# Two-layer transformer trunk with two attention kinds and a seven-product feed-forward

A Trainium2 kernel in Tile, and a series of changes to it. Each change is traced through the code, then its result is given.

Each layer runs attention and then a squared-ReLU feed-forward, whose two products are done by a seven-product block scheme over four groups. Weights arrive by DMA, are split into `whi`/`wlo` pairs on the scalar and vector engines, and each product with a weight is three matmuls summed in PSUM. `opening` builds the quarters of `T_hi`/`T_lo` from `hxs`, which lie in the 32 KiB pool `at` (`ap_`). The buffers that stay open take about 180 of the 224 KiB of a partition, so the pools `ff` and `ro`, 36 KiB together, are opened in the space of `at` once `actx` has closed it. `line` chains the ops passed to it, per engine, in code order; data and slot waits are generated, and a slot is released only after every access of its earlier tile.

## The inputs

The reference program's inputs, by name, type and shape:

~~~text
x: float32 [1, 512, 1024]
w_in: float32 [2, 1024, 3072]
w_o: float32 [2, 1024, 1024]
attn_norm: float32 [2, 1024]
subln_norm: float32 [2, 128]
lam_q1: float32 [2, 64]
lam_k1: float32 [2, 64]
lam_q2: float32 [2, 64]
lam_k2: float32 [2, 64]
mlp_norm: float32 [2, 1024]
w_ff1: float32 [2, 1024, 4096]
w_ff2: float32 [2, 4096, 1024]
final_norm: float32 [1024]
~~~

## The kernel

This version passes the check below. Parts that the changes do not touch are left out, as marked.

~~~python
import math
from contextlib import ExitStack
import concourse.bass as bass
import concourse.tile as tile
from concourse import mybir
from concourse.masks import make_identity
from concourse._compat import with_exitstack
F32 = mybir.dt.float32
F32R = mybir.dt.float32r
BF16 = mybir.dt.bfloat16
AF = mybir.ActivationFunctionType
ALU = mybir.AluOpType
AX = mybir.AxisListType
PSUM = bass.MemoryType.PSUM
P = 128
S = 512
D = 1024
L = 2
FF = 4096
KC = D // P
FC = FF // P
GROUPS = 4
GP = FC // GROUPS // 2
EPS = 1e-6
SCALE = 0.125
NEG = -1.0e30
MMC = 0.000422
M256 = 0.114
ORDER = ("d0", "d1", "w0", "d2", "d3", "s0", "w1", "s1", "u0", "s2", "s3", "u1")
LAG2, LAG3, KSB = 2, 3, 7
MTB = 1
TB = 4
WARM = 10
RA, RB = (21, 20), (32, 31)
MAN = ()
_CTX = {}
DLY_R, DLY_D, DLY_S = 3.5, 8.0, 6.0
TAIL, ATT, DENSE, CAP = 6.0, 52.3, 147.5, 0.1
FORMS = ("11", "21", "x1", "22", "x2", "x3", "x4")
SIDE = {"11": 0, "x4": 1, "21": 2, "x3": 3, "x1": 4, "x2": 5, "22": 6}
HOME = {"11": 0, "21": 1, "x1": 0, "22": 2, "x2": 0, "x3": 1, "x4": 0}
TAPS = {"11": ("r", 1, 0), "21": ("s", 1, 0), "x1": ("t", 0, 1), "22": ("t", 1, 1),
        "x2": ("r", 1, 1), "x3": ("r", 0, 1), "x4": ("r", 0, 0)}
CAME = (4, 5, 6, 7, 0, 1, 2, 3)
QUADS = ("11", "12", "22", "21")
HALVES = ("1", "2", "5", "6", "7", "3", "4")
LAYS = (("5", 1), ("6", 0), ("6", 1), ("7", 0))
FSLOT = {"11": 1, "21": 3, "x1": 4, "22": 3, "x2": 1, "x3": 0, "x4": 2}
SBQ, SBK, SBV, DFQ, DFK, DFV = (i * 512 for i in range(6))
def _unit_list():
    units = []
    def qk(l, cq, ck, b):
        units.append(("p", l, cq + b * P))
        units.append(("p", l, ck + b * P))
    for l in range(L):
# ... lines 56 to 68 left out
        for g in range(GROUPS):
# ... lines 70 to 72 left out
            for form in FORMS:
                for c in range(GP // 2):
                    units.append(("f", l, g, form, c))
    return units
_UNITS = _unit_list()
_AT = {u: i for i, u in enumerate(_UNITS)}
_RING = [i for i, u in enumerate(_UNITS) if u[0] not in "fq"]
_SLOT = {u: n for n, u in enumerate(_RING)}
_QUAD = [(l, g, q, c) for l in range(L) for g in range(GROUPS) for c in range(GP // 2) for q in QUADS]
class _Weights:
    def __init__(self, nc, dram, rawp, splp):
        self.nc, self.dram, self.rawp = nc, dram, rawp
        self.loaded = self.split = self.used = self.turn = 0
        self.raw, self.tiles, self.home, self.then = {}, {}, {}, {}
        self.depth = 3
        self.cap = sum(_UNITS[i][1] == 0 for i in _RING)
        self.pools = [splp]
        self.stop, self.gate = len(_UNITS), None
        self.owner = {}
    def load(self, n):
        while self.loaded < min(n, self.cap):
            i = _RING[self.loaded]
            t = self.rawp.tile([P, 1024], F32, tag="raw", name=f"raw{i}")
            self.nc.sync.dma_start(t, self.dram[self.loaded])
            self.raw[i] = t
            self.loaded += 1
    def split_part(self, i, a, b):
        nc = self.nc
        if i not in self.tiles and i in self.home:
            self.tiles[i] = self.home[i]
        if i not in self.tiles:
            k = self.spot(i)
            self.owner[k] = i
            self.turn = k + 1
            pool = self.pools[k > 1]
            hi = pool.tile([P, 1024], F32R, tag="whi", name=f"whi{i}")
            lo = pool.tile([P, 1024], F32R, tag="wlo", name=f"wlo{i}")
            self.tiles[i] = (hi, lo)
        hi, lo = self.tiles[i]
        raw = self.raw[i]
        h = nc.scalar.activation(hi[:, a:b], raw[:, a:b], AF.Copy)
        self.last = h, nc.vector.tensor_tensor(
            out=lo[:, a:b], in0=raw[:, a:b], in1=hi[:, a:b].bitcast(F32), op=ALU.subtract)
        if _UNITS[i][0] in "fq":
            self.line(*self.last)
        if self.gate and i < self.gate[0]:
            self.gate[2](self.last[1], self.gate[1])
    def pairs(self):
        return 3 * len(self.pools) - 1
    def spot(self, i):
        n = self.pairs() if _UNITS[i][0] in "fqo" else 2
        return self.turn % n if self.turn < n else 0
    def do_split(self, n, ahead=None):
        while self.split < min(n, self.stop):
            i = self.split
            kind = _UNITS[i][0]
            if ahead is not None and i > ahead and self.owner.get(self.spot(i), -1) >= ahead:
                break
            if kind not in "fq":
                self.load(_SLOT[i] + 1)
            self.split_part(i, 0, 1024)
            self.split += 1
            if kind not in "fq":
                self.load(_SLOT[i] + self.depth)
            for fn in self.then.pop(i, ()):
                fn()
    def next(self, kind, less=0):
        i = self.used
        assert _UNITS[i][0] in kind
        self.used += 1
        if i > 0:
            self.do_split(i + self.pairs() - less, i)
        while len(self.pools) == 1 and 3 < i < self.split < i + 4 and (
                self.split in self.home or self.owner.get(self.spot(self.split), -1) < i):
            if self.split >= self.stop:
                break
            self.do_split(self.split + 1)
        return self.tiles.pop(i)
@with_exitstack
def trunk(ctx, tc, xT, w, w1, w2, gains, gfin, lamv, cos, sin, out):
    nc = tc.nc
    cp = ctx.enter_context(tc.tile_pool(name="cp", bufs=1))
    wraw = ctx.enter_context(tc.tile_pool(name="wraw", bufs=3))
    wspl = ctx.enter_context(tc.tile_pool(name="wspl", bufs=2))
    edge_pool = ctx.enter_context(tc.tile_pool(name="edge", bufs=1, side="right"))
    edge_pool.tile([P, 120], F32, tag="lead2", name="lead2")
    ps = ctx.enter_context(tc.tile_pool(name="ps", bufs=2, space=PSUM))
    banks = {"t": 2, "mm": 2, "s": 3, "o": 1}
    turn = [0]
    def bank(tag, name):
        if tag == "any":
            tag = ("mm", "s", "s", "mm", "s")[turn[0] % 5]
            turn[0] += 1
        return ps.tile([P, 512], F32, tag=tag, name=name, bufs=banks[tag])
    if MAN:
        ctx.enter_context(tc.manual_schedule(engines={getattr(mybir.EngineType, e) for e in MAN}))
    W = _Weights(nc, w, wraw, wspl)
    cp.tile([P, 96], F32, tag="lead", name="lead")
    x = cp.tile([P, KC, S], F32, tag="x", name="x")
    h_hi = cp.tile([P, KC, S], F32R, tag="h_hi", name="h_hi")
    h_lo = cp.tile([P, KC, S], F32R, tag="h_lo", name="h_lo")
    ssq = cp.tile([P, S], F32, tag="ssq", name="ssq")
    rbc = ssq
    cs = cp.tile([P, 2, S], F32, tag="cs", name="cs")
    cos_t, sin_t = cs[:, 0, :], cs[:, 1, :]
    edge = cp.tile([P, S], F32, tag="edge", name="edge")
    ident = edge[:, 384:512]
    lam_sm = cp.tile([P, L, 2], F32, tag="lamsm", name="lam_sm")
    lam_ex = cp.tile([P, L, 2], F32, tag="lamex", name="lam_ex")
    g_all = cp.tile([P, 42], F32, tag="g", name="g_all")
    nc.scalar.dma_start(g_all, gains)
    raws = [wraw.tile([P, 1024], F32, tag="raw", name=f"raw{i}") for i in range(2)]
# ... lines 185 to 193 left out
    mhalf = cp.tile([P, 4], F32, tag="mhalf", name="mhalf")
    nc.vector.memset(mhalf, -0.5)
    nc.gpsimd.memset(edge[:, 0:384], 0.0)
    prime = cp.tile([P, 1], F32, tag="prime", name="prime")
# ... lines 198 to 202 left out
    def gcol(which, l, c):
        i = {"attn": l * 8, "mlp": 16 + l * 8, "final": 32, "sub": 40 + l}[which] + c
        return g_all[:, i : i + 1]
    nlam = cp.tile([P, L], F32, tag="nlam", name="nlam")
    gsub = cp.tile([P, L], F32, tag="gsub", name="gsub")
    rcol = cp.tile([P, 4], F32, tag="rcol", name="rcol")
    ms = cp.tile([P, 4], F32, tag="ms", name="ms")
    fin = cp.tile([P, 32], F32, tag="fin", name="fin")
    cp.tile([P, 112], F32, tag="trail", name="trail")
    def split(hi, lo, src):
        return nc.scalar.activation(hi, src, AF.Copy), nc.vector.tensor_tensor(
            out=lo, in0=src, in1=hi.bitcast(F32), op=ALU.subtract)
    def make_h(c, g):
        a = nc.scalar.activation(h_hi[:, c, :], x[:, c, :], AF.Copy, scale=g)
        return a, nc.vector.scalar_tensor_tensor(
            out=h_lo[:, c, :], in0=x[:, c, :], scalar=g, in1=h_hi[:, c, :].bitcast(F32),
            op0=ALU.mult, op1=ALU.subtract)
    def add_sq(c, first, sqt, eng=nc.gpsimd):
        if first:
            return nc.scalar.activation(ssq, x[:, c, :], AF.Square), None
        sq = sqt("sq")
        s = nc.scalar.activation(sq, x[:, c, :], AF.Square)
        return s, eng.tensor_tensor(out=ssq, in0=ssq, in1=sq, op=ALU.add)
    def behind(a, b):
        tc.add_manual_dep(a.ins, b.ins.name, mybir.DependencyInfo(
            mybir.DependencyClass.NoSync, mybir.DependencyReason.DATA), reason="order")
    line_ends = [None, None]
    def line(a=None, v=None):
        for n, op in enumerate((a, v)):
            if op is not None:
                if line_ends[n] is not None:
                    behind(op, line_ends[n])
                line_ends[n] = op
    W.line = line
    def rms_a(src, inv_n, col, name, floor=None):
        pt = bank("t", "rs_" + name)
        for j in range(4):
            nc.tensor.transpose(pt[:, j * P : (j + 1) * P], src[:, j * P : (j + 1) * P], ident)
        nc.vector.tensor_reduce(out=ms, in_=pt.rearrange("p (j f) -> p j f", j=4), axis=AX.X, op=ALU.add)
        if floor is None:
            nc.vector.tensor_scalar(out=ms, in0=ms, scalar1=inv_n, scalar2=EPS, op0=ALU.mult, op1=ALU.add)
        else:
            nc.vector.scalar_tensor_tensor(out=ms, in0=ms, scalar=inv_n, in1=floor, op0=ALU.mult, op1=ALU.add)
        nc.gpsimd.tensor_tensor(out=col, in0=ms, in1=mhalf, op=ALU.pow)
        return col
    def rms_b(bc, name, col, tag="t"):
        pb = bank(tag, "rb_" + name)
        for j in range(4):
            nc.tensor.transpose(pb[:, j * P : (j + 1) * P], col[:, j : j + 1].to_broadcast([P, P]), ident)
        nc.scalar.copy(bc, pb)
    def three(pt, a, b, first, last, onto=False):
        ah, al = a
        bh, bl = b
        nc.tensor.matmul(pt, ah, bh, start=first, stop=False, skip_group_check=onto)
        nc.tensor.matmul(pt, ah, bl, start=False, stop=False, skip_group_check=onto)
        nc.tensor.matmul(pt, al, bh, start=False, stop=last, skip_group_check=onto)
    def hpair(c):
        return h_hi[:, c, :], h_lo[:, c, :]
    def wpair(u, c, n=P):
        return u[0][:, c * n : (c + 1) * n], u[1][:, c * n : (c + 1) * n]
    def block(name, tag="mm"):
        pt = bank(tag, name)
        u = W.next("px")
        for c in range(KC):
            three(pt, wpair(u, c), hpair(c), c == 0, c == KC - 1)
            yield pt if c == KC - 1 else None
    def constants(a2):
        nc.sync.dma_start(cos_t, cos)
        nc.sync.dma_start(sin_t, sin)
        lam_in = a2.tile([P, L * 4 * 64], F32, tag="t", name="lam_in", bufs=TB)
        nc.sync.dma_start(lam_in, lamv.partition_broadcast(P))
        lam4 = lam_in.rearrange("p (l j d) -> p l j d", l=L, j=4)
        lam_pr = a2.tile([P, L, 2, 128], F32, tag="t", name="lam_pr", bufs=TB)[:, :, :, 0:64]
        for l in range(L):
            for m in range(2):
                nc.vector.tensor_mul(lam_pr[:, l, m, :], lam4[:, l, 2 * m, :], lam4[:, l, 2 * m + 1, :])
                nc.vector.tensor_reduce(out=lam_sm[:, l, m : m + 1], in_=lam_pr[:, l, m, :], axis=AX.X, op=ALU.add)
        nc.scalar.activation(lam_ex.rearrange("p l m -> p (l m)"), lam_sm.rearrange("p l m -> p (l m)"), AF.Exp)
        for l in range(L):
            li = 0.8 - 0.6 * math.exp(-0.3 * l)
            nc.vector.tensor_sub(nlam[:, l : l + 1], lam_ex[:, l, 1:2], lam_ex[:, l, 0:1])
            nc.vector.tensor_scalar_add(nlam[:, l : l + 1], nlam[:, l : l + 1], -li)
            nc.vector.tensor_scalar_mul(gsub[:, l : l + 1], gcol("sub", l, 0), 1.0 - li)
    opened_by = []
    for l in range(L):
        last = l == L - 1
        with ExitStack() as actx:
            upper = ExitStack()
            ap_ = actx.enter_context(tc.tile_pool(name=f"at{l}", bufs=1))
            av = upper.enter_context(tc.tile_pool(name=f"av{l}", bufs=1))
            a2 = upper.enter_context(tc.tile_pool(name=f"a2{l}", bufs=2, side="right"))
            a3 = upper.enter_context(tc.tile_pool(name=f"a3{l}", bufs=2, side="right"))
            md_hi = ap_.tile([P, 4, S], F32R, tag="mdh", name=f"mdh{l}")
            md_lo = ap_.tile([P, 4, S], F32R, tag="mdl", name=f"mdl{l}")
            vs = av.tile([P, 4, 8, P], F32R, tag="vs", name=f"vs{l}")
            vd_hi = ap_.tile([P, 4, 512], F32R, tag="vdh", name=f"vdh{l}")
            vd_lo = ap_.tile([P, 4, 512], F32R, tag="vdl", name=f"vdl{l}")
            ms_hi, ms_lo = vd_hi, vd_lo
            vs_all = vs.rearrange("p k b c -> p (k b c)")
            vs_parts = [vs_all[:, n * 1024 : n * 1024 + 1024] for n in range(4)]
            md_parts = [m[:, 2 * i : 2 * i + 2, :].rearrange("p e t -> p (e t)") for i in range(2) for m in (md_hi, md_lo)]
            def at_home(n, p):
                for i in range(2):
                    W.home[n + i] = p[2 * i], p[2 * i + 1]
            def tt(name):
                return a2.tile([P, S], F32, tag="t", name=name, bufs=TB)
            def parts(name):
                return a2.tile([P, 2, 2, S], F32R, tag="hl", name=name)
            if l == 0:
                for c in range(KC):
                    if c % 2 == 0:
                        for i in range(2):
                            W.split_part(i, c * P, (c + 2) * P)
                    opened = make_h(c, gcol("attn", 0, c))
                W.split = 2
                at_home(2, md_parts)
                squares = [add_sq(c, c == 0, tt, nc.vector) for c in range(KC)]
                behind(squares[0][0], opened[0])
                behind(squares[1][1], opened[1])
                for a, b in zip(squares[1:], squares):
                    behind(a[0], b[0])
                W.do_split(3)
                behind(squares[2][0], W.last[0])
                behind(squares[2][1], W.last[1])
                W.do_split(4)
                constants(a2)
                at_home(6, vs_parts)
            else:
                pts0, h = opened_by[0]
                opened_by[0] = pts0
                W.stop = len(_UNITS)
                at_home(W.used, vs_parts)
                at_home(W.used + 4, md_parts)
                for n in (1, 2):
                    W.do_split(W.used + n)
                    behind(W.last[1], h[1])
                squares = [add_sq(c, n == 0, tt, nc.vector) for n, c in enumerate(CAME)]
                for n in (0, 1):
                    behind(squares[n][n], h[n])
                for p, q in zip(squares[1:], squares):
                    behind(p[0], q[0])
                behind(squares[1][1], W.last[1])
                W.gate = W.used + 6, squares[-1][1], behind
            def values(kind, pr, tags):
                pts = [bank(tag, f"v{l}{kind}{pr}{i}") for i, tag in enumerate(tags)]
                for half in range(2):
                    u = W.next("v")
                    for tb in range(4):
                        pt = pts[tb // 2]
                        to = pt[:, tb % 2 * 256 : tb % 2 * 256 + 256]
                        hs = slice(tb * P, tb * P + P)
                        for c in range(4):
                            k = 4 * half + c
                            three(to, (h_hi[:, k, hs], h_lo[:, k, hs]), wpair(u, c, 256),
                                  k == 0 and tb % 2 == 0, k == KC - 1 and tb % 2 == 1)
                            yield 3 * M256
                        if half == 1 and tb % 2 == 1:
                            evict_v(pt, kind, pr, tb - 1)
            def evict_v(pt, kind, pr, tb0):
# ... lines 362 to 382 left out
            def defer(delay, fn):
                later.append((clock[0] + delay, fn))
                later.sort(key=lambda e: e[0])
            def stack_tiles(kind, b, which):
                nm = f"{l}{kind}{b}{which}"
                out = [a2.tile([P, 2, S], F32R, tag="st" + which, name="st" + nm)]
                if which == "k":
                    out.append(a2.tile([P, 2, S], F32R, tag="kl", name="kl" + nm))
                stacks[(kind, b, which)] = out
                return out
            def move(dst, src):
                nc.sync.dma_start(dst.bitcast(F32), src.bitcast(F32))
            def evict_s(pt, kind, b, which):
# ... lines 396 to 439 left out
            def scores(pt, st, m, i):
                wd = P * (i + 1)
                wp = max(wd, 256)
                q = st["q"][0]
                k, kl = st["k"]
                qs = slice(i * P, (i + 1) * P)
                nc.tensor.matmul(pt[:, 0:wp], q[:, m, qs], k[:, m, 0:wp], start=True, stop=False)
                nc.tensor.matmul(pt[:, 0:wp], q[:, m, qs], kl[:, m, 0:wp], start=False, stop=True)
            def s1_sb(u):
# ... lines 449 to 451 left out
                for i in (2 * half, 2 * half + 1):
# ... lines 453 to 456 left out
                    keep = a2.tile([P, S], F32, tag="ks", name="keep" + nm, bufs=KSB)
                    sig = a2.tile([P, S], F32, tag="ks", name="sig" + nm, bufs=KSB)
                    C = a3.tile([P, S + 1], F32, tag="C", name="C" + nm)
# ... lines 460 to 468 left out
            def s1_df(u):
# ... lines 470 to 472 left out
                if half == 0:
                    tops[b] = a3.tile([P, 4], F32, tag="top", name=f"top{l}{b}", bufs=3)
                top = tops[b]
                for i in (2 * half, 2 * half + 1):
                    wd = P * (i + 1)
                    nm = f"{l}d{b}{i}"
                    sm = a3.tile([P, 5], F32, tag="sm", name="sm" + nm, bufs=4)
# ... lines 480 to 482 left out
                    for m in range(2):
                        pt = bank("s", f"S{nm}{m}") if both is None else both[:, 256 * m : 256 * m + 256]
                        scores(pt, st, m, i)
                        p = a2.tile([P, S], F32, tag="ks", name=f"p{nm}{m}", bufs=KSB)
# ... lines 487 to 514 left out
                    yield max(wd, 256) * (2 if both is None else 4) * MMC
            def table(fn, last):
                a = nc.scalar.activation(prime, mhalf[:, 0:1], fn)
                behind(a, last)
            def s2(u):
# ... lines 520 to 522 left out
                if half == 0:
                    turned[key] = [a2.tile([P, 1280], F32R, tag=t, name=t + nm) for t in ("zh", "zl")]
# ... lines 525 to 533 left out
            def s3(u):
# ... lines 535 to 540 left out
                def wide(t):
                    return t.rearrange("p (r c) -> p r c", r=2)[:, :, 0:256]
# ... lines 543 to 557 left out
                if kind == "s":
                    if m == 0:
                        heads[("mt", b)] = a2.tile([P, S], F32, tag="mt", name=f"mt{l}{b}", bufs=MTB)
# ... lines 561 to 566 left out
                else:
                    os_ = a2.tile([P, S], F32, tag="mt", name=f"os{l}{b}", bufs=MTB)
# ... lines 569 to 571 left out
                    rc = a3.tile([P, 4], F32, tag="rc", name=f"rc{l}{b}")
# ... lines 573 to 584 left out
            def ok(key):
                return ready.get(key, 1e9) <= clock[0]
            late = []
            def start_norm():
                b, os_, sqo, rc = late[0]
                floor = a3.tile([P, 4], F32, tag="floor", name=f"floor{l}{b}")
                nc.vector.scalar_tensor_tensor(
                    out=floor, in0=tops[b], scalar=EPS, in1=tops[b], op0=ALU.mult, op1=ALU.mult)
                dgs[b] = rms_a(sqo, 1.0 / P, rc, f"d{l}{b}", floor)
                return 0.43
            def finish():
                b, os_, _, _ = late.pop(0)
                rb = tt(f"rb{l}{b}")
                rms_b(rb, f"d{l}{b}", dgs[b], "s")
                nc.gpsimd.tensor_mul(os_, os_, rb)
                split(md_hi[:, b, :], md_lo[:, b, :], os_)
                return 0.43
# ... lines 602 to 720 left out
            fr = right.enter_context(tc.tile_pool(name=f"fr{l}", bufs=1, side="right"))
            f2 = right.enter_context(tc.tile_pool(name=f"f2{l}", bufs=3, side="right"))
            kept = [[fr.tile([P, 1024], F32, tag=f"q{k}{c}", name=f"q{k}{c}_{l}") for c in range(GP // 2)] for k in range(3)]
            T_hi = fr.tile([P, KC, S], F32R, tag="T_hi", name=f"T_hi{l}")
            T_lo = fr.tile([P, KC, S], F32R, tag="T_lo", name=f"T_lo{l}")
            F = [fr.tile([P, 1024], F32, tag=f"F{n}", name=f"F{n}{l}") for n in range(4)]
            homes = {("y", c): kept[1][c] for c in range(GP // 2)}
            hxs = [ap_.tile([P, 4, S], F32, tag=t, name=f"hx{l}{t}") for t in ("mdh", "mdl")]
            W.pools.append(f2)
            def quad1(g, q, c):
                return w1[((l * GROUPS + g) * GP // 2 + c) * len(QUADS) + QUADS.index(q)]
            def quad(g, q, c):
                return w2[((l * GROUPS + g) * GP // 2 + c) * len(QUADS) + QUADS.index(q)]
            def fill(what, g, c):
                t = homes[(what, c)] if what in "yw" else kept["x.z".index(what)][c]
                for q in {"y": "1", "z": "2", "x": "5", "w": "4"}[what] + {"y": "7", "x": "63"}.get(what, ""):
                    W.raw[_AT[("q", l, g, q, c)]] = t
                paced(nc.sync.dma_start(t, quad1(g, {"y": "11", "z": "12", "x": "21", "w": "22"}[what], c)))
                if what == "x":
                    nc.gpsimd.dma_start(t, quad1(g, "22", c), accum_op=ALU.add)
            def paced(d):
                if not W.free:
                    tc.add_manual_dep(d.ins, W.last[1].ins.name, mybir.DependencyInfo(
                        mybir.DependencyClass.Sync, mybir.DependencyReason.DATA), reason="turn")
            def sum1(what, g, c):
                i = _AT[("q", l, g, "5", c)]
                t, by = W.raw[i], W.raw[_AT[("q", l, g, "1" if what == "y" else "2", c)]]
                line(v=nc.vector.tensor_add(t, t, by))
                if what == "y":
                    nc.gpsimd.dma_start(by, quad1(g, "21", c), accum_op=ALU.add)
            def fetch(g, form, c):
                t = kept[HOME[form]][c]
                W.raw[_AT[("f", l, g, form, c)]] = t
                paced(nc.sync.dma_start(t, quad(g, form, c)))
            def grow(g, form, q, c, over=None):
                t = kept[HOME[form]][c]
                if over:
                    paced(nc.sync.dma_start(t, quad(g, over, c)))
                else:
                    paced(nc.gpsimd.dma_start(t, quad(g, q, c), accum_op=ALU.add))
                    W.raw[_AT[("f", l, g, form, c)]] = t
            def then(kind, g, form, c, fn, *args):
                W.then.setdefault(_AT[(kind, l, g, form, c)], []).append(lambda: fn(*args))
            lo_t, hi_t = slice(0, 256), slice(256, 512)
            def t_part(k, t):
                split(T_hi[:, 4 * k : 4 * k + 4, t], T_lo[:, 4 * k : 4 * k + 4, t], hxs[k][:, :, t])
            def opening(n):
                b12, b11, b22, b21 = (hxs[k][:, :, t] for k in range(2) for t in (lo_t, hi_t))
                if n == 0:
                    nc.vector.tensor_sub(b11, b11, b12)
                    t_part(0, hi_t)
                elif n == 1:
                    nc.vector.tensor_sub(b21, b22, b21)
                    nc.vector.tensor_sub(b12, b22, b12)
                    nc.vector.scalar_tensor_tensor(
                        out=b22, in0=b22, scalar=-1.0, in1=b11, op0=ALU.mult, op1=ALU.subtract)
                    t_part(1, lo_t)
                elif n == 2:
                    t_part(0, lo_t)
                elif n == 3:
                    nc.vector.tensor_add(b21, b21, b11)
                    t_part(1, hi_t)
            def tables():
                if not last:
                    W.cap = len(_RING)
                    W.load(W.loaded + W.depth)
                    nc.sync.dma_start(cos_t, cos)
                    nc.sync.dma_start(sin_t, sin)
                else:
                    for i, t in enumerate((cos_t, sin_t)):
                        nc.sync.dma_start(t, gfin[512 * i : 512 * i + 512].partition_broadcast(P))
                        nc.scalar.activation(t, t, AF.Copy, scale=math.sqrt(D) * (-1.0 if i else 1.0))
            for g in range(GROUPS):
                for c in range(GP // 2):
                    then("q", g, "5", c, sum1, "y", g, c)
                    then("q", g, "6", c, sum1, "z", g, c)
                    then("q", g, "2" if g else "7", c, fetch, g, "21", c)
                    then("q", g, "7", c, fetch, g, "22", c)
                    then("q", g, "3", c, fetch, g, "11", c)
                    then("f", g, "11", c, grow, g, "x1", "12", c)
                    then("f", g, "21", c, grow, g, "x3", "", c, "12")
                    then("f", g, "x1", c, grow, g, "x2", "22", c)
                    if c:
                        for c_ in range(GP // 2):
                            then("f", g, "x1", c, grow, g, "x3", "22", c_)
                    then("f", g, "x2", c, grow, g, "x4", "21", c)
                    if g + 1 < GROUPS:
                        then("f", g, "11", c, fill, "w", g + 1, c)
                        then("q", g, "7", c, fill, "y", g + 1, c)
                        then("f", g, "x3", c, fill, "z", g + 1, c)
                        then("f", g, "x4", c, fill, "x", g + 1, c)
                    elif c:
                        then("q", g, "4", c, tables)
# ... lines 814 to 819 left out
        with ExitStack() as fctx:
            fp = fctx.enter_context(tc.tile_pool(name=f"ff{l}", bufs=1))
            rolls = fctx.enter_context(tc.tile_pool(name=f"ro{l}", bufs=2))
            Y = fp.tile([P, 2, 2, 2, 512], F32, tag="Y", name=f"Y{l}")
            F.append(fp.tile([P, 1024], F32, tag="F4", name=f"F4{l}"))
            homes.update({("y", c): wraw.tile([P, 1024], F32, tag="raw", name=f"yw{l}{c}") for c in range(GP // 2)})
            homes["w", 0] = wraw.tile([P, 1024], F32, tag="raw", name=f"ww{l}")
# ... lines 827 to 830 left out
            MOVES = {"1": (0, hi_t, 0), "2": (4, hi_t, 0), "3": (4, lo_t, 0), "4": (4, hi_t, 1), "5": (0, hi_t, 1),
                     "6": (4, lo_t, 1), "7": (0, lo_t, 1)}
            def mover(q, cc):
                k, t, which = MOVES[q]
                a, b = ((h_hi, h_lo), (T_hi, T_lo))[which]
                return a[:, k + cc, t], b[:, k + cc, t]
            sums, put_off = {}, []
            def come_to():
                for fn in put_off:
                    fn()
                put_off.clear()
            def tap(q, c, pt):
                def f(n):
                    return F[n][:, 512 * c : 512 * c + 512]
                def bend(n, scale=1.0, src=None):
                    for o, i, fn, by in ((f(n), src, AF.Relu, scale), (f(n), None, AF.Square, 1.0)):
                        put_off.append(lambda o=o, i=i, fn=fn, by=by: line(
                            nc.scalar.activation(o, o if i is None else i, fn, scale=by)))
                if q == "1":
                    line(nc.scalar.copy(f(1), pt))
                elif q == "2":
                    line(v=nc.vector.tensor_add(f(1), f(1), pt))
                    bend(1)
                elif q == "6":
                    line(nc.scalar.copy(f(0), pt))
                elif q == "7":
                    line(nc.scalar.copy(f(2), pt))
                    line(v=nc.vector.tensor_add(f(2), f(2), sums[("b", c)]))
                    bend(2, -1.0)
                elif q == "4":
                    bend(3, -1.0, pt)
                elif q == "3":
                    line(v=nc.vector.tensor_add(f(0), f(0), pt))
                    bend(0)
            rolled = {}
            def roll(form):
                nm = f"{form}{l}"
                hi = rolls.tile([P, 1024], F32R, tag="Ah", name="Ah" + nm)
                lo = rolls.tile([P, 1024], F32R, tag="Al", name="Al" + nm)
                rolled[form] = hi, lo
                return split(hi, lo, F[FSLOT[form]])
            def less(o, i, j):
                line(v=nc.vector.scalar_tensor_tensor(
                    out=F[o], in0=F[i], scalar=-1.0, in1=F[j], op0=ALU.mult, op1=ALU.subtract))
            def behind_3():
                line(v=nc.vector.tensor_sub(F[4], F[2], F[0]))
                line(v=nc.vector.tensor_sub(F[0], F[1], F[0]))
                less(1, 4, 1)
            def behind_4():
                line(*roll("21"))
                less(3, 1, 3)
            fresh = set(range(4))
            def place(tb, j):
                return Y[:, tb // 2, j, tb % 2, :]
# ... lines 885 to 892 left out
            def column(tb):
                return fin[:, tb : tb + 1]
            def turned(tb, j):
                pt = bank("t", f"xT{tb}{j}")
                for k in range(4):
                    nc.tensor.transpose(pt[:, k * P : (k + 1) * P], x[:, 4 * j + k, tb * P : (tb + 1) * P], ident)
                return pt
            def settle(tb, j):
                o = place(tb, j)
                nc.scalar.activation(o, o, AF.Copy, scale=column(tb))
            def lay(tb, j):
                o = place(tb, j)
                n = 24 * j + tb
                line(v=nc.vector.scalar_tensor_tensor(
                    out=o, in0=turned(tb, j), scalar=fin[:, n : n + 1], in1=o, op0=ALU.mult, op1=ALU.add))
            def add_to(tb, j, src):
                o = place(tb, j)
                return nc.vector.scalar_tensor_tensor(
                    out=o, in0=src, scalar=column(tb), in1=o, op0=ALU.mult, op1=ALU.add)
            def back(c):
                pt = bank("t", f"yT{l}{c}")
                for tb in range(4):
                    nc.tensor.transpose(pt[:, tb * P : (tb + 1) * P], place(tb, c // 4)[:, c % 4 * P : (c % 4 + 1) * P], ident)
                nc.vector.tensor_tensor(
                    out=x[:, c, :], in0=x[:, c, :], in1=pt, op=ALU.add if c < 4 else ALU.subtract)
                return make_h(c, gcol("attn", l + 1, c))
            def square(tb, j, src=None):
                line(nc.scalar.activation(
                    ft(f"junk{tb}{j}"), place(tb, j) if src is None else src, AF.Square,
                    accum_out=fin[:, 4 * tb + 4 + j : 4 * tb + 5 + j]))
            def root(tb, j):
                m = [fin[:, 4 * tb + 4 + n : 4 * tb + 5 + n] for n in range(4)]
                nc.gpsimd.tensor_tensor(out=m[2], in0=m[1 - j], in1=fin[:, 20 + tb : 21 + tb], op=ALU.add)
                line(v=nc.vector.tensor_add(m[2], m[2], m[j]))
                nc.gpsimd.tensor_tensor(out=m[3], in0=m[2], in1=mhalf[:, 0:1], op=ALU.pow)
            def weigh(tb, j):
                o = place(tb, j)
                line(v=nc.vector.tensor_mul(o, o, (cos_t, sin_t)[j]))
            def store(tb, j, src=None, queue=None):
                o = place(tb, j)
                r = fin[:, 4 * tb + 7 : 4 * tb + 8]
# ... lines 934 to 938 left out
                (queue or nc.sync).dma_start(out[tb, :, 512 * j : 512 * j + 512], o)
            def ft(name):
                n = turn[0] = turn[0] + 1
                return F[3 + n // 2 % 2][:, 512 * (n % 2) : 512 * (n % 2) + 512]
# ... lines 943 to 956 left out
            for g in range(GROUPS):
                end = g == GROUPS - 1
                kinds = iter(("s", "s", "s", "mm", "mm", "o"))
                for q in HALVES:
                    for c in range(GP // 2):
                        if g == 0:
                            opening({("1", 0): 1, ("2", 0): 2, ("2", 1): 3}.get((q, c)))
                        u = W.next("q")
                        come_to()
                        spot = {"1": "a", "2": "c", "5": "b", "3": "b"}.get(q, "a")
                        if q in "125":
                            sums[(spot, c)] = bank(next(kinds), f"f{q}{l}{g}{c}")
                        pt = sums[(spot, c)]
                        for i in range(2):
                            for cc in range(4):
                                three(pt[:, 256 * i : 256 * i + 256], wpair(u, 4 * i + cc), mover(q, cc),
                                      q in "125" and i == cc == 0, i == 1 and cc == 3, q not in "125")
                        tap(q, c, pt)
                        if (g, q, c) == (1, "1", 0):
                            ptr = bank("t", f"rs_m{l}")
                            for j in range(4):
                                nc.tensor.transpose(ptr[:, j * P : (j + 1) * P], ssq[:, j * P : (j + 1) * P], ident)
                            nc.vector.tensor_reduce(
                                out=r2, in_=ptr.rearrange("p (j f) -> p j f", j=4), axis=AX.X, op=ALU.add)
                            nc.vector.tensor_scalar(
                                out=r2, in0=r2, scalar1=1.0 / D, scalar2=EPS, op0=ALU.mult, op1=ALU.add)
                            if last:
                                nc.vector.scalar_tensor_tensor(
                                    out=fin[:, 20:24], in0=r2, scalar=D * EPS, in1=r2, op0=ALU.mult, op1=ALU.mult)
                                nc.vector.tensor_scalar_mul(fin[:, 24:28], r2, -1.0)
                            else:
                                nc.vector.reciprocal(r2, r2)
                        if last and g in (1, 2) and (q, c) in LAYS:
                            lay(LAYS.index((q, c)), g - 1)
                        if c:
                            put_off.append({
                                "2": lambda: line(*roll("11")),
                                "3": behind_3,
                                "4": behind_4,
                            }.get(q, lambda: None))
                come_to()
                chains = {}
                for f, form in enumerate(FORMS):
                    chain, i, j = TAPS[form]
                    fresh_bank = chain not in chains
                    if fresh_bank:
                        chains[chain] = [bank(("s", "s", "s", "mm", "mm", "o")[2 * len(chains) + r], f"{form}{l}{g}{r}")
                                         for r in range(2)]
                    to = chains[chain]
                    us = [W.next("f", 99) for c in range(GP // 2)]
                    first = W.used - 2
                    hi, lo = rolled[form]
                    for r in range(2):
# ... lines 1010 to 1034 left out
                        elif tail and form == "x3":
# ... lines 1036 to 1038 left out
                            if r:
                                for t in (2, 3):
                                    root(t, 1)
                                for t in (2, 0, 1):
                                    weigh(t, 1)
                    if tail and form == "x1":
                        for t in (2, 3):
                            square(t, 0)
                    if g == 0 and f >= 3:
                        for k in range(2 * f - 6, 2 * f - 4):
                            line(*add_sq(k, k == 0, ft, nc.vector))
            if not last:
                W.pools.pop()
                W.stop = W.used + 2
                us = [W.next("x"), W.next("x")]
                pts = [bank("mm", f"p{l + 1}{i}") for i in range(2)]
                for n, c in enumerate(CAME):
                    if n in (2, 3):
                        for c_ in (CAME[4:6], CAME[6:])[n - 2]:
                            h = back(c_)
                    for i in range(2):
                        three(pts[i], wpair(us[i], c), hpair(c), n == 0, c == CAME[-1])
                opened_by.append((pts, h))
        right.close()
def _layout(inputs):
    import numpy as np
    w_in, w_o, w1, w2 = (np.asarray(inputs[k]) for k in ("w_in", "w_o", "w_ff1", "w_ff2"))
    wu = np.zeros((len(_RING), P, 1024), np.float32)
    for i, n in enumerate(_RING):
        u = _UNITS[n]
        kind, l = u[0], u[1]
        if kind == "p":
            blk = w_in[l, :, u[2] : u[2] + P]
        elif kind == "x":
            c = [cb + P * u[2] + 64 * m + 32 * u[3] for cb in (DFQ, DFK) for m in range(2)]
            blk = np.concatenate([w_in[l, :, a : a + 32] for a in c], 1)
        elif kind == "v":
            blk = w_in[l, 512 * u[3] : 512 * u[3] + 512, u[2] : u[2] + 2 * P]
        else:
            blk = w_o[l, 512 * u[2] : 512 * u[2] + 512, 256 * u[3] : 256 * u[3] + 256]
        n = blk.shape[1]
        m = blk.size // P
        wu[i, :, :m] = blk.reshape(-1, P, n).transpose(1, 0, 2).reshape(P, m)
    wq = np.zeros((len(_QUAD), P, 2, 512), np.float32)
    wp = np.zeros((len(_QUAD), P, 2, 4, P), np.float32)
    for n, (l, g, q, c) in enumerate(_QUAD):
        for i in range(2):
            f = 2 * (GP * g + 2 * c + i) + int(q[0]) - 1
            d = 512 * (int(q[1]) - 1)
            wq[n, :, i] = w2[l, f * P : f * P + P, d : d + 512]
            wp[n, :, i] = w1[l, d : d + 512, f * P : f * P + P].reshape(4, P, P).transpose(1, 0, 2)
    x = np.asarray(inputs["x"])
    xT = np.ascontiguousarray(x.reshape(S, KC, P).transpose(1, 2, 0))
    an, mn, fn, sn = (np.asarray(inputs[k]) for k in ("attn_norm", "mlp_norm", "final_norm", "subln_norm"))
    gains = np.concatenate([an.reshape(L * KC, P), mn.reshape(L * KC, P), fn.reshape(KC, P), sn], 0)
    lam = np.stack([np.asarray(inputs[k]) for k in ("lam_q1", "lam_k1", "lam_q2", "lam_k2")], 1)
    inv = (1.0 / (np.float32(10000.0) ** (np.arange(0, 64, 2, dtype=np.float32) / np.float32(64)))).astype(np.float32)
    ang = (np.arange(S, dtype=np.float32)[None, :] * inv[:, None]).astype(np.float64)
    cs, sn_ = np.cos(ang).astype(np.float32), np.sin(ang).astype(np.float32)
    return {
        "xT": xT,
        "w": wu,
        "w1": wp.reshape(len(_QUAD), P, 1024),
        "w2": wq.reshape(len(_QUAD), P, 1024),
        "gains": np.ascontiguousarray(gains.T),
        "gfin": np.ascontiguousarray(fn.reshape(D)),
        "lamv": np.ascontiguousarray(lam.reshape(-1)),
        "cos": np.concatenate([cs * np.float32(SCALE)] * 2 + [cs] * 2, 0),
        "sin": np.concatenate([sn_ * np.float32(SCALE)] * 2 + [sn_] * 2, 0),
    }
def kernel(**inputs):
# ... lines 1110 to 1117 left out
    for name, a in laid.items():
        arrays[f"in_{name}"] = a
        args.append(nc.dram_tensor(f"in_{name}", a.shape, _mybir.dt.from_np(a.dtype), kind="ExternalInput").ap())
    args.append(nc.dram_tensor("out_xT", (4, P, D), F32, kind="ExternalOutput").ap())
# ... lines 1122 to 1126 left out
~~~

## The check

Each version is built for the chip and then run in the instruction-level simulator with its race detector on. The run must end, and the outputs must be finite and agree with the reference within bounds. A version can fail by a data race (a PSUM bank conflict among them), a semaphore race, a deadlock, NaN or inf, wrong values, a read of memory that it has not written, or a refusal by the build. The simulator fills memory that was never written with NaN and refuses most reads of bytes that still belong to an earlier tile. Tile gives a tile its slot at its first write; tiles of one tag take their slots in the order in which the code first writes them, while other ready work may be reordered; a deadlock over slots is found when the kernel is built.

## Change 1, to the kernel above

~~~diff
--- before.py
+++ after.py
@@ -87,7 +87,6 @@
         self.depth = 3
         self.cap = sum(_UNITS[i][1] == 0 for i in _RING)
         self.pools = [splp]
-        self.stop, self.gate = len(_UNITS), None
         self.owner = {}
     def load(self, n):
         while self.loaded < min(n, self.cap):
@@ -115,15 +114,13 @@
             out=lo[:, a:b], in0=raw[:, a:b], in1=hi[:, a:b].bitcast(F32), op=ALU.subtract)
         if _UNITS[i][0] in "fq":
             self.line(*self.last)
-        if self.gate and i < self.gate[0]:
-            self.gate[2](self.last[1], self.gate[1])
     def pairs(self):
         return 3 * len(self.pools) - 1
     def spot(self, i):
         n = self.pairs() if _UNITS[i][0] in "fqo" else 2
         return self.turn % n if self.turn < n else 0
     def do_split(self, n, ahead=None):
-        while self.split < min(n, self.stop):
+        while self.split < min(n, len(_UNITS)):
             i = self.split
             kind = _UNITS[i][0]
             if ahead is not None and i > ahead and self.owner.get(self.spot(i), -1) >= ahead:
@@ -142,11 +139,6 @@
         self.used += 1
         if i > 0:
             self.do_split(i + self.pairs() - less, i)
-        while len(self.pools) == 1 and 3 < i < self.split < i + 4 and (
-                self.split in self.home or self.owner.get(self.spot(self.split), -1) < i):
-            if self.split >= self.stop:
-                break
-            self.do_split(self.split + 1)
         return self.tiles.pop(i)
 @with_exitstack
 def trunk(ctx, tc, xT, w, w1, w2, gains, gfin, lamv, cos, sin, out):
@@ -298,12 +290,6 @@
             vd_hi = ap_.tile([P, 4, 512], F32R, tag="vdh", name=f"vdh{l}")
             vd_lo = ap_.tile([P, 4, 512], F32R, tag="vdl", name=f"vdl{l}")
             ms_hi, ms_lo = vd_hi, vd_lo
-            vs_all = vs.rearrange("p k b c -> p (k b c)")
-            vs_parts = [vs_all[:, n * 1024 : n * 1024 + 1024] for n in range(4)]
-            md_parts = [m[:, 2 * i : 2 * i + 2, :].rearrange("p e t -> p (e t)") for i in range(2) for m in (md_hi, md_lo)]
-            def at_home(n, p):
-                for i in range(2):
-                    W.home[n + i] = p[2 * i], p[2 * i + 1]
             def tt(name):
                 return a2.tile([P, S], F32, tag="t", name=name, bufs=TB)
             def parts(name):
@@ -315,7 +301,9 @@
                             W.split_part(i, c * P, (c + 2) * P)
                     opened = make_h(c, gcol("attn", 0, c))
                 W.split = 2
-                at_home(2, md_parts)
+                for i in range(2):
+                    W.home[2 + i] = tuple(
+                        m[:, 2 * i : 2 * i + 2, :].rearrange("p e t -> p (e t)") for m in (md_hi, md_lo))
                 squares = [add_sq(c, c == 0, tt, nc.vector) for c in range(KC)]
                 behind(squares[0][0], opened[0])
                 behind(squares[1][1], opened[1])
@@ -326,23 +314,6 @@
                 behind(squares[2][1], W.last[1])
                 W.do_split(4)
                 constants(a2)
-                at_home(6, vs_parts)
-            else:
-                pts0, h = opened_by[0]
-                opened_by[0] = pts0
-                W.stop = len(_UNITS)
-                at_home(W.used, vs_parts)
-                at_home(W.used + 4, md_parts)
-                for n in (1, 2):
-                    W.do_split(W.used + n)
-                    behind(W.last[1], h[1])
-                squares = [add_sq(c, n == 0, tt, nc.vector) for n, c in enumerate(CAME)]
-                for n in (0, 1):
-                    behind(squares[n][n], h[n])
-                for p, q in zip(squares[1:], squares):
-                    behind(p[0], q[0])
-                behind(squares[1][1], W.last[1])
-                W.gate = W.used + 6, squares[-1][1], behind
             def values(kind, pr, tags):
                 pts = [bank(tag, f"v{l}{kind}{pr}{i}") for i, tag in enumerate(tags)]
                 for half in range(2):
@@ -849,7 +820,9 @@
                 if q == "1":
                     line(nc.scalar.copy(f(1), pt))
                 elif q == "2":
-                    line(v=nc.vector.tensor_add(f(1), f(1), pt))
+                    put_off.append(lambda: line(v=nc.vector.tensor_add(f(1), f(1), pt)))
+                    if g:
+                        come_to()
                     bend(1)
                 elif q == "6":
                     line(nc.scalar.copy(f(0), pt))
@@ -959,10 +932,12 @@
                 kinds = iter(("s", "s", "s", "mm", "mm", "o"))
                 for q in HALVES:
                     for c in range(GP // 2):
-                        if g == 0:
-                            opening({("1", 0): 1, ("2", 0): 2, ("2", 1): 3}.get((q, c)))
+                        n = {("2", 0): 1, ("5", 0): 2, ("7", 0): 3}.get((q, c))
+                        if g == 0 and n:
+                            opening(n)
                         u = W.next("q")
-                        come_to()
+                        if g or q not in "256":
+                            come_to()
                         spot = {"1": "a", "2": "c", "5": "b", "3": "b"}.get(q, "a")
                         if q in "125":
                             sums[(spot, c)] = bank(next(kinds), f"f{q}{l}{g}{c}")
@@ -1049,7 +1024,6 @@
                             line(*add_sq(k, k == 0, ft, nc.vector))
             if not last:
                 W.pools.pop()
-                W.stop = W.used + 2
                 us = [W.next("x"), W.next("x")]
                 pts = [bank("mm", f"p{l + 1}{i}") for i in range(2)]
                 for n, c in enumerate(CAME):
@@ -1058,7 +1032,12 @@
                             h = back(c_)
                     for i in range(2):
                         three(pts[i], wpair(us[i], c), hpair(c), n == 0, c == CAME[-1])
-                opened_by.append((pts, h))
+                squares = [add_sq(c, n == 0, ft, nc.vector) for n, c in enumerate(CAME)]
+                for n in (0, 1):
+                    behind(squares[n][n], h[n])
+                for p, q in zip(squares[1:], squares):
+                    behind(p[0], q[0])
+                opened_by.append(pts)
         right.close()
 def _layout(inputs):
     import numpy as np
~~~

The change drops the `stop`/`gate` machinery, eager splitting and most `at_home` uses, moves the next layer's squares into the feed-forward tail, and delays openings and the `"2"` tap's work in group 0. Two things are to be checked: whether `opening(3)` finishes reading `hxs` before `roll("11")` first writes `Ah`/`Al`, and whether the moved squares' `ft` scratch in `F` holds no live data.

`hxs` are tiles of `ap_`, and `rolls` is opened in the space of that pool after `actx` has closed it, so the first `Ah`/`Al` wait until every access of `hxs` is done. In group 0 `if g or q not in "256":` skips `come_to()` for halves `"2"`, `"5"` and `"6"`, so the `"2"` adds, the bends and `roll("11")` stay in `put_off` until `("7", 0)`. There `opening(n)` with n = 3 is called before `W.next("q")` and `come_to()`. The steps of `opening` are not on `line`. Every read of `hxs` is therefore emitted ahead of the roll, and none is tied behind it.

`ft` hands out the four halves of `F[3]` and `F[4]`. The moved squares stand after the loop over `GROUPS`, where all seven forms of the last group have been emitted. Their matmuls take `rolled[form]`, which is `Ah`/`Al`, and not `F`. No later line of the layer reads `F`, and `right.close()` follows the squares. The scratch holds nothing live. Without `stop` a split in the tail may go one unit further, but units of kinds outside `"fq"` are not on `line`, so a split that waits for its slot does not hold back the matmuls that free it.

Verdict: it passes the check.

Result: the version passed the check.

## Change 2, to the kernel above

~~~diff
--- before.py
+++ after.py
@@ -253,9 +253,9 @@
     def three(pt, a, b, first, last, onto=False):
         ah, al = a
         bh, bl = b
-        nc.tensor.matmul(pt, ah, bh, start=first, stop=False, skip_group_check=onto)
-        nc.tensor.matmul(pt, ah, bl, start=False, stop=False, skip_group_check=onto)
-        nc.tensor.matmul(pt, al, bh, start=False, stop=last, skip_group_check=onto)
+        return (nc.tensor.matmul(pt, ah, bh, start=first, stop=False, skip_group_check=onto),
+                nc.tensor.matmul(pt, ah, bl, start=False, stop=False, skip_group_check=onto),
+                nc.tensor.matmul(pt, al, bh, start=False, stop=last, skip_group_check=onto))
     def hpair(c):
         return h_hi[:, c, :], h_lo[:, c, :]
     def wpair(u, c, n=P):
@@ -326,16 +326,14 @@
                 behind(squares[2][1], W.last[1])
                 W.do_split(4)
                 constants(a2)
-                at_home(6, vs_parts)
             else:
                 pts0, h = opened_by[0]
                 opened_by[0] = pts0
                 W.stop = len(_UNITS)
                 at_home(W.used, vs_parts)
                 at_home(W.used + 4, md_parts)
-                for n in (1, 2):
-                    W.do_split(W.used + n)
-                    behind(W.last[1], h[1])
+                W.do_split(W.used + 1)
+                behind(W.last[1], h[1])
                 squares = [add_sq(c, n == 0, tt, nc.vector) for n, c in enumerate(CAME)]
                 for n in (0, 1):
                     behind(squares[n][n], h[n])
@@ -343,6 +341,7 @@
                     behind(p[0], q[0])
                 behind(squares[1][1], W.last[1])
                 W.gate = W.used + 6, squares[-1][1], behind
+                W.do_split(W.used + 2)
             def values(kind, pr, tags):
                 pts = [bank(tag, f"v{l}{kind}{pr}{i}") for i, tag in enumerate(tags)]
                 for half in range(2):
@@ -762,24 +761,16 @@
             def then(kind, g, form, c, fn, *args):
                 W.then.setdefault(_AT[(kind, l, g, form, c)], []).append(lambda: fn(*args))
             lo_t, hi_t = slice(0, 256), slice(256, 512)
-            def t_part(k, t):
-                split(T_hi[:, 4 * k : 4 * k + 4, t], T_lo[:, 4 * k : 4 * k + 4, t], hxs[k][:, :, t])
             def opening(n):
                 b12, b11, b22, b21 = (hxs[k][:, :, t] for k in range(2) for t in (lo_t, hi_t))
                 if n == 0:
-                    nc.vector.tensor_sub(b11, b11, b12)
-                    t_part(0, hi_t)
-                elif n == 1:
-                    nc.vector.tensor_sub(b21, b22, b21)
-                    nc.vector.tensor_sub(b12, b22, b12)
-                    nc.vector.scalar_tensor_tensor(
-                        out=b22, in0=b22, scalar=-1.0, in1=b11, op0=ALU.mult, op1=ALU.subtract)
-                    t_part(1, lo_t)
-                elif n == 2:
-                    t_part(0, lo_t)
-                elif n == 3:
-                    nc.vector.tensor_add(b21, b21, b11)
-                    t_part(1, hi_t)
+                    line(v=nc.vector.tensor_sub(b12, b11, b12))
+                else:
+                    o, i = ((b22, b12), (b11, b11), (b21, b21))[n - 1]
+                    line(v=nc.vector.scalar_tensor_tensor(
+                        out=o, in0=b22, scalar=-1.0, in1=i, op0=ALU.mult, op1=ALU.subtract))
+                src, k, t = ((b12, 0, hi_t), (b22, 1, lo_t), (b11, 0, lo_t), (b21, 1, hi_t))[n]
+                line(*split(T_hi[:, 4 * k : 4 * k + 4, t], T_lo[:, 4 * k : 4 * k + 4, t], src))
             def tables():
                 if not last:
                     W.cap = len(_RING)
@@ -793,7 +784,7 @@
             for g in range(GROUPS):
                 for c in range(GP // 2):
                     then("q", g, "5", c, sum1, "y", g, c)
-                    then("q", g, "6", c, sum1, "z", g, c)
+                    then("q", g, "6" if g else "7", c, sum1, "z", g, c)
                     then("q", g, "2" if g else "7", c, fetch, g, "21", c)
                     then("q", g, "7", c, fetch, g, "22", c)
                     then("q", g, "3", c, fetch, g, "11", c)
@@ -959,8 +950,9 @@
                 kinds = iter(("s", "s", "s", "mm", "mm", "o"))
                 for q in HALVES:
                     for c in range(GP // 2):
-                        if g == 0:
-                            opening({("1", 0): 1, ("2", 0): 2, ("2", 1): 3}.get((q, c)))
+                        n = {("2", 0): 1, ("5", 0): 2, ("7", 0): 3}.get((q, c))
+                        if g == 0 and n:
+                            opening(n)
                         u = W.next("q")
                         come_to()
                         spot = {"1": "a", "2": "c", "5": "b", "3": "b"}.get(q, "a")
@@ -969,8 +961,11 @@
                         pt = sums[(spot, c)]
                         for i in range(2):
                             for cc in range(4):
-                                three(pt[:, 256 * i : 256 * i + 256], wpair(u, 4 * i + cc), mover(q, cc),
-                                      q in "125" and i == cc == 0, i == 1 and cc == 3, q not in "125")
+                                ops = three(pt[:, 256 * i : 256 * i + 256], wpair(u, 4 * i + cc), mover(q, cc),
+                                            q in "125" and i == cc == 0, i == 1 and cc == 3, q not in "125")
+                                if False:
+                                    behind(ops[0], pe_end)
+                        pe_end = ops[2]
                         tap(q, c, pt)
                         if (g, q, c) == (1, "1", 0):
                             ptr = bank("t", f"rs_m{l}")
@@ -990,7 +985,7 @@
                             lay(LAYS.index((q, c)), g - 1)
                         if c:
                             put_off.append({
-                                "2": lambda: line(*roll("11")),
+                                "27"[g == 0]: lambda: line(*roll("11")),
                                 "3": behind_3,
                                 "4": behind_4,
                             }.get(q, lambda: None))
~~~

The change rewrites `opening` as one subtraction per step on `line`, spreads its calls to later halves, postpones group 0's `roll("11")` and `sum1` `"z"`, and reorders early splits. Two things are to be checked: whether all `opening` reads of `hxs` precede the first writes of `Ah`/`Al`, and whether `sum1` `"z"` reads `kept[2]` before `fetch` of `"22"` overwrites it.

In group 0 `"27"[g == 0]` is `"7"`, so `roll("11")` is queued after the tap of `("7", 1)` and run by `come_to()` at `("3", 0)`. Steps 1, 2 and 3 of `opening` are called at `("2", 0)`, `("5", 0)` and `("7", 0)`. On `line` all of them precede the roll, so the release of `hxs`, whose pool gives its space to `rolls`, needs nothing that stands behind the roll. Each quarter is also in time: `MOVES` sends step 1's to `"6"`, step 2's to `"7"` and step 3's to `"4"`. Step 2 computes `b22 - b12` and step 3 `b22 + b11 - b12 - b21` in the original blocks, the same values.

`sum1` with `"z"` adds `kept[2][c]` into `kept[0][c]`. The group 0 hooks of `"7"` are registered as `sum1`, `fetch` of `"21"`, `fetch` of `"22"` and `fill` of `"y"` for group 1, and `do_split` runs them in list order. `HOME["22"]` is 2, so the refill is emitted after the read and waits for it. The sum is in `kept[0]` before half `"3"` is split.

Verdict: it passes the check.

Result: the version passed the check.

## Change 3, on top of change 2

~~~diff
--- before.py
+++ after.py
@@ -950,7 +950,7 @@
                 kinds = iter(("s", "s", "s", "mm", "mm", "o"))
                 for q in HALVES:
                     for c in range(GP // 2):
-                        n = {("2", 0): 1, ("5", 0): 2, ("7", 0): 3}.get((q, c))
+                        n = {("2", 0): 1, ("5", 0): 2, ("3", 0): 3}.get((q, c))
                         if g == 0 and n:
                             opening(n)
                         u = W.next("q")
@@ -963,7 +963,7 @@
                             for cc in range(4):
                                 ops = three(pt[:, 256 * i : 256 * i + 256], wpair(u, 4 * i + cc), mover(q, cc),
                                             q in "125" and i == cc == 0, i == 1 and cc == 3, q not in "125")
-                                if False:
+                                if i == cc == 0 and (q, c) != ("1", 0):
                                     behind(ops[0], pe_end)
                         pe_end = ops[2]
                         tap(q, c, pt)
~~~

The change moves `opening(3)` from half `"7"` to half `"3"` and orders each half's first matmul behind the previous half's last one within a group. Two things are to be checked: whether `opening(3)` still reads `hxs` before the `roll("11")` run by `come_to` writes `Ah`/`Al`, and whether the `pe_end` edges form no cycle with `line` and slot waits.

At `("3", 0)` the code calls `opening(n)` first, then `u = W.next("q")`, then `come_to()`. In group 0 `roll("11")` is queued after the tap of `("7", 1)` and is run by exactly that `come_to()`. `opening(3)` is therefore ahead of the roll on both chains of `line`, and `hxs` can be released before the roll first writes `Ah` and `Al`. The quarter it builds, `T_hi` and `T_lo` at `(4, hi_t, 1)`, is read only by half `"4"`, which comes after `"3"`.

`behind(ops[0], pe_end)` ties the first matmul of a half to the last matmul of the half before it, in the order of emission. `("1", 0)` is exempt, so `pe_end` is always bound. With five pairs, `W.next` for unit i splits up to unit i + 4, whose slot was that of unit i - 1, and the matmuls of that unit are already emitted. `line` edges also follow code order. Every edge and every slot wait points to earlier code, so no cycle exists.

Verdict: it passes the check.

Result: the version passed the check.

## Change 4, on top of change 2

~~~diff
--- before.py
+++ after.py
@@ -142,11 +142,6 @@
         self.used += 1
         if i > 0:
             self.do_split(i + self.pairs() - less, i)
-        while len(self.pools) == 1 and 3 < i < self.split < i + 4 and (
-                self.split in self.home or self.owner.get(self.spot(self.split), -1) < i):
-            if self.split >= self.stop:
-                break
-            self.do_split(self.split + 1)
         return self.tiles.pop(i)
 @with_exitstack
 def trunk(ctx, tc, xT, w, w1, w2, gains, gfin, lamv, cos, sin, out):
@@ -963,7 +958,7 @@
                             for cc in range(4):
                                 ops = three(pt[:, 256 * i : 256 * i + 256], wpair(u, 4 * i + cc), mover(q, cc),
                                             q in "125" and i == cc == 0, i == 1 and cc == 3, q not in "125")
-                                if False:
+                                if i == cc == 0 and (q, c) != ("1", 0):
                                     behind(ops[0], pe_end)
                         pe_end = ops[2]
                         tap(q, c, pt)
~~~

The change removes the eager splitting loop from `_Weights.next` and orders each half's first matmul behind the previous half's last one within a group. Two things are to be checked: whether `do_split` alone gives every unit its `whi`/`wlo` or home tile without a circular slot wait, and whether the `pe_end` edges are consistent with the splits and `line` order those matmuls depend on.

`next` calls `self.do_split(i + self.pairs() - less, i)` before `self.tiles.pop(i)`. The removed loop ran only with one pool, where `pairs()` is 2, so the call reaches units i and i + 1. The break in `do_split` needs a unit beyond `ahead`, so the wanted unit is never skipped. A unit split ahead takes only a spot whose owner is below `ahead`, a unit already handed out, whose matmuls need no weight pair but their own. A unit with a home is split no earlier than in the version it starts from, yet before its matmuls; there the home already had to stay intact over that stretch. No slot wait turns back.

In the loop over `GROUPS` two pools are open, so the removed loop never ran there. `W.next` reaches unit i + 4, which takes the slot of unit i - 1, and that unit's matmuls are emitted. `behind(ops[0], pe_end)` joins consecutive halves in emission order, and on `line` `opening(3)` at `("7", 0)` precedes `roll("11")` at `("3", 0)`. All edges point backwards.

Verdict: it passes the check.

Result: the version passed the check.

## Change 5, on top of change 1

~~~diff
--- before.py
+++ after.py
@@ -733,24 +733,16 @@
             def then(kind, g, form, c, fn, *args):
                 W.then.setdefault(_AT[(kind, l, g, form, c)], []).append(lambda: fn(*args))
             lo_t, hi_t = slice(0, 256), slice(256, 512)
-            def t_part(k, t):
-                split(T_hi[:, 4 * k : 4 * k + 4, t], T_lo[:, 4 * k : 4 * k + 4, t], hxs[k][:, :, t])
             def opening(n):
                 b12, b11, b22, b21 = (hxs[k][:, :, t] for k in range(2) for t in (lo_t, hi_t))
                 if n == 0:
-                    nc.vector.tensor_sub(b11, b11, b12)
-                    t_part(0, hi_t)
-                elif n == 1:
-                    nc.vector.tensor_sub(b21, b22, b21)
-                    nc.vector.tensor_sub(b12, b22, b12)
-                    nc.vector.scalar_tensor_tensor(
-                        out=b22, in0=b22, scalar=-1.0, in1=b11, op0=ALU.mult, op1=ALU.subtract)
-                    t_part(1, lo_t)
-                elif n == 2:
-                    t_part(0, lo_t)
-                elif n == 3:
-                    nc.vector.tensor_add(b21, b21, b11)
-                    t_part(1, hi_t)
+                    line(v=nc.vector.tensor_sub(b12, b11, b12))
+                else:
+                    o, i = ((b22, b12), (b11, b11), (b21, b21))[n - 1]
+                    line(v=nc.vector.scalar_tensor_tensor(
+                        out=o, in0=b22, scalar=-1.0, in1=i, op0=ALU.mult, op1=ALU.subtract))
+                src, k, t = ((b12, 0, hi_t), (b22, 1, lo_t), (b11, 0, lo_t), (b21, 1, hi_t))[n]
+                line(*split(T_hi[:, 4 * k : 4 * k + 4, t], T_lo[:, 4 * k : 4 * k + 4, t], src))
             def tables():
                 if not last:
                     W.cap = len(_RING)
@@ -764,7 +756,7 @@
             for g in range(GROUPS):
                 for c in range(GP // 2):
                     then("q", g, "5", c, sum1, "y", g, c)
-                    then("q", g, "6", c, sum1, "z", g, c)
+                    then("q", g, "6" if g else "7", c, sum1, "z", g, c)
                     then("q", g, "2" if g else "7", c, fetch, g, "21", c)
                     then("q", g, "7", c, fetch, g, "22", c)
                     then("q", g, "3", c, fetch, g, "11", c)
@@ -820,9 +812,7 @@
                 if q == "1":
                     line(nc.scalar.copy(f(1), pt))
                 elif q == "2":
-                    put_off.append(lambda: line(v=nc.vector.tensor_add(f(1), f(1), pt)))
-                    if g:
-                        come_to()
+                    line(v=nc.vector.tensor_add(f(1), f(1), pt))
                     bend(1)
                 elif q == "6":
                     line(nc.scalar.copy(f(0), pt))
@@ -936,8 +926,7 @@
                         if g == 0 and n:
                             opening(n)
                         u = W.next("q")
-                        if g or q not in "256":
-                            come_to()
+                        come_to()
                         spot = {"1": "a", "2": "c", "5": "b", "3": "b"}.get(q, "a")
                         if q in "125":
                             sums[(spot, c)] = bank(next(kinds), f"f{q}{l}{g}{c}")
~~~

The change rewrites `opening` as single subtractions on `line`, moves group 0's `sum1` `"z"` to `"7"`, and restores the immediate `"2"` add and unconditional `come_to`. Two things are to be checked: whether `Ah`/`Al` from `roll("11")` take their bytes only after `opening(3)` has read `hxs`, and whether `sum1` `"z"` reads `kept[2]` before `fetch` of `"22"` refills it.

`roll("11")` is queued after the tap of `("2", 1)` and, with `come_to()` called in every half, runs at `("5", 0)`. `opening(3)` is called at `("7", 0)`, four halves later, and its steps now go through `line`. `rolls` lies in the space of `ap_`, which is given back only when every access of `hxs` is done.

The circle closes as follows. The activation that first writes `Ah` waits for the release of `hxs`. That release waits for `opening(3)`, which reads `b22` and `b21`. Its `scalar_tensor_tensor` stands on the vector chain of `line` behind the roll's subtraction into `Al`. That subtraction reads the `Ah` that the activation has not written. No earlier tile uses the two `Ah` slots, but their space never comes free.

The other place holds: in group 0 `sum1` with `"z"` heads the hooks of `"7"`, ahead of `fetch` of `"22"`, so `kept[2]` is read before its refill. The wait at `Ah` still has no end.

Verdict: it deadlocks.

Result: the version deadlocked.

~~~text
DeadlockException: Deadlock detected!
  line 1090, in kernel: with _tile.TileContext(nc, **_CTX) as tc:
~~~

## Change 6, on top of change 2

~~~diff
--- before.py
+++ after.py
@@ -954,7 +954,8 @@
                         if g == 0 and n:
                             opening(n)
                         u = W.next("q")
-                        come_to()
+                        if g or q not in "256":
+                            come_to()
                         spot = {"1": "a", "2": "c", "5": "b", "3": "b"}.get(q, "a")
                         if q in "125":
                             sums[(spot, c)] = bank(next(kinds), f"f{q}{l}{g}{c}")
@@ -963,7 +964,7 @@
                             for cc in range(4):
                                 ops = three(pt[:, 256 * i : 256 * i + 256], wpair(u, 4 * i + cc), mover(q, cc),
                                             q in "125" and i == cc == 0, i == 1 and cc == 3, q not in "125")
-                                if False:
+                                if i == cc == 0 and (q, c) != ("1", 0):
                                     behind(ops[0], pe_end)
                         pe_end = ops[2]
                         tap(q, c, pt)
~~~

The change skips `come_to` in group 0 for halves `"2"`, `"5"` and `"6"`, and orders each half's first matmul behind the previous half's last one within a group. Two things are to be checked: whether the postponed `bend` steps on `F[1]` all run before `roll("11")` reads it, and whether the `pe_end` edges and the new `line` order contain no circular wait.

In group 0 the tap of `"2"` adds into `f(1)` at once and puts a Relu and a Square per `c` into `put_off`. `come_to()` is skipped through `"6"`, so these four steps run at `("7", 0)`. `roll("11")` is queued only after the tap of `("7", 1)`, because `"27"[g == 0]` is `"7"`, and runs at `("3", 0)`. Both are on the scalar chain of `line` in that order. The next writer of `F[1]` is `behind_3`, run at `("4", 0)`. The roll thus reads the finished `F[1]`.

`opening(3)` is called at `("7", 0)` before `come_to()`, so on `line` it precedes both the bends and the roll. The release of `hxs`, which `Ah` and `Al` wait for, depends on nothing behind the roll. `behind(ops[0], pe_end)` ties each half's first matmul to the previous half's last, already emitted, with `("1", 0)` exempt. The slots that the splits wait for belong to units whose matmuls precede them. All edges point to earlier code.

Verdict: it passes the check.

Result: the version passed the check.

## Change 7, on top of change 3

~~~diff
--- before.py
+++ after.py
@@ -950,7 +950,7 @@
                 kinds = iter(("s", "s", "s", "mm", "mm", "o"))
                 for q in HALVES:
                     for c in range(GP // 2):
-                        n = {("2", 0): 1, ("5", 0): 2, ("3", 0): 3}.get((q, c))
+                        n = {("2", 0): 1, ("5", 0): 2, ("7", 0): 3}.get((q, c))
                         if g == 0 and n:
                             opening(n)
                         u = W.next("q")
@@ -985,7 +985,7 @@
                             lay(LAYS.index((q, c)), g - 1)
                         if c:
                             put_off.append({
-                                "27"[g == 0]: lambda: line(*roll("11")),
+                                "2": lambda: line(*roll("11")),
                                 "3": behind_3,
                                 "4": behind_4,
                             }.get(q, lambda: None))
~~~

The change moves `opening(3)` back from half `"3"` to half `"7"` and queues `roll("11")` after half `"2"` in every group, group 0 included. Two things are to be checked: whether `F[1]` is complete for both `c` when `roll("11")` reads it, and whether the first writes of `Ah`/`Al` can be placed given that `opening(3)` reads `hxs` at half `"7"`.

The bends of `F[1]` for c = 0 run in `come_to()` at `("2", 1)`. Those for c = 1 are queued by the tap of `("2", 1)`, and `roll("11")` is appended after them. `come_to()` at `("5", 0)` runs Relu, Square and then the roll, all on `line`, so `F[1]` is complete for both values of `c` when it is read.

`opening(2)` is called at `("5", 0)` ahead of that `come_to()`, but `opening(3)` comes at `("7", 0)`, four halves after the roll. `Ah` and `Al` belong to `rolls`, opened in the space of the closed `ap_`, and that space is held while `hxs` has accesses outstanding. So the activation writing `Ah` waits for the release of `hxs`; the release waits for `opening(3)`; `line` puts its vector step behind the roll's subtraction into `Al`; and that subtraction needs `Ah`. The two slots of `Ah` have had no earlier tile, yet neither can be placed. The circle admits no schedule.

Verdict: it deadlocks.

Result: the version deadlocked.

~~~text
DeadlockException: Deadlock detected!
  line 1117, in kernel: with _tile.TileContext(nc, **_CTX) as tc:
~~~

## Change 8, on top of change 3

~~~diff
--- before.py
+++ after.py
@@ -961,11 +961,8 @@
                         pt = sums[(spot, c)]
                         for i in range(2):
                             for cc in range(4):
-                                ops = three(pt[:, 256 * i : 256 * i + 256], wpair(u, 4 * i + cc), mover(q, cc),
-                                            q in "125" and i == cc == 0, i == 1 and cc == 3, q not in "125")
-                                if i == cc == 0 and (q, c) != ("1", 0):
-                                    behind(ops[0], pe_end)
-                        pe_end = ops[2]
+                                three(pt[:, 256 * i : 256 * i + 256], wpair(u, 4 * i + cc), mover(q, cc),
+                                      q in "125" and i == cc == 0, i == 1 and cc == 3, q not in "125")
                         tap(q, c, pt)
                         if (g, q, c) == (1, "1", 0):
                             ptr = bank("t", f"rs_m{l}")
@@ -985,7 +982,7 @@
                             lay(LAYS.index((q, c)), g - 1)
                         if c:
                             put_off.append({
-                                "27"[g == 0]: lambda: line(*roll("11")),
+                                "2": lambda: line(*roll("11")),
                                 "3": behind_3,
                                 "4": behind_4,
                             }.get(q, lambda: None))
~~~

The change removes the matmul ordering edges between halves and queues `roll("11")` after half `"2"` in every group, leaving `opening(3)` at half `"3"`. Two things are to be checked: whether `Ah`/`Al` first take their bytes only once `opening(3)` has read `hxs`, and whether matmuls accumulating into the shared `sums` banks keep their order against the `tap` reads without `pe_end`.

`roll("11")` is queued after the tap of `("2", 1)` in every group, and in group 0 `come_to()` runs it at `("5", 0)`. `opening(3)` is called at `("3", 0)`, six halves later, and its steps are on `line`. `Ah` and `Al` are tiles of `rolls`, which is opened where `ap_` was closed, and `hxs` are tiles of `ap_` with reads still to come.

The first write of `Ah` therefore waits for `hxs` to be released. The release needs the reads of `b22` and `b21` in `opening(3)`. Its vector step is chained behind the roll's subtraction into `Al`, and that subtraction reads `Ah`. The chain returns to its start, and no order satisfies it.

The second place holds. Bank `"a"` of one `c` is a single tile: the tap of `"1"` copies it, and `"6"` adds onto it without a start flag. The access history orders that read before the later matmuls without `pe_end`. The circle at `Ah` remains, so no schedule can be built.

Verdict: it deadlocks.

Result: the version deadlocked.

~~~text
DeadlockException: Deadlock detected!
  line 1114, in kernel: with _tile.TileContext(nc, **_CTX) as tc:
~~~
